# A change to a kernel

A Trainium2 kernel in raw Bass. Each change is traced through the code before it is run; then its result is given, and at the end why.

## The inputs

From the reference program:

~~~python
D_MODEL = 2048
BATCH = 1
SEQ = 512
DEPTH = 1
DEC_BATCH = 8
DEC_SEQ = 8
PAST_LEN = 1024
PAGE_SIZE = 128
N_HEADS = 8
HEAD_DIM = 64
V_DIM = 2 * HEAD_DIM
QK_COLS = N_HEADS * 2 * HEAD_DIM
ATTN_WIDTH = N_HEADS * V_DIM
Q_BLOCK = 128
SUBLN_EPS = 1e-5
MASK_VALUE = -1e30
POOL_WINDOWS = (2, 4, 8, 16)
N_POOL_GROUPS = len(POOL_WINDOWS)
POOL_WIDTH = D_MODEL // 2
POOL_GROUP_DIM = POOL_WIDTH // N_POOL_GROUPS
POOL_STATE = max(POOL_WINDOWS) - 1
N_BRANCHES = 2
GATE_COLS = N_BRANCHES * D_MODEL
IN_COLS = 2 * QK_COLS + ATTN_WIDTH + POOL_WIDTH + GATE_COLS
PEER_HEADS = 8
PEER_KEYS = 128
PEER_EXPERTS = PEER_KEYS * PEER_KEYS
PEER_HALF = 128
PEER_QDIM = 2 * PEER_HALF
PEER_TOPK = 16
PEER_BLOCK = 128
NORM_EPS = 1e-6
kernel_name = "diffattn_pool_peer_hybrid_step"
~~~

The reference program's inputs, by name, type and shape:

~~~text
x_prompt: float32 [1, 512, 2048]
x_sample: float32 [8, 8, 2048]
cache_k: float32 [1, 80, 128, 8, 2, 64]
cache_v: float32 [1, 80, 128, 8, 128]
state_pool: float32 [1, 8, 15, 1024]
page_table: int32 [8, 8]
norm1_g: float32 [1, 2048]
w_in: float32 [1, 2048, 8192]
b_gate: float32 [1, 4096]
lambda_q1: float32 [1, 64]
lambda_k1: float32 [1, 64]
lambda_q2: float32 [1, 64]
lambda_k2: float32 [1, 64]
subln_g: float32 [1, 128]
w_attn_branch: float32 [1, 1024, 2048]
pool_w: float32 [1, 4, 256, 256]
pool_scale: float32 [1, 1024]
w_pool_branch: float32 [1, 1024, 2048]
w_out: float32 [1, 2048, 2048]
norm2_g: float32 [1, 2048]
w_peer_q: float32 [1, 2048, 2048]
peer_sub_keys: float32 [1, 8, 2, 128, 128]
peer_u: float32 [1, 16384, 2048]
peer_v: float32 [1, 16384, 2048]
norm_f_g: float32 [2048]
~~~

## The kernel

This version passes the check below. Parts that the changes do not touch are left out, as marked.

~~~python
import math
import numpy as np
import concourse.bass as bass
from concourse import mybir
from contextlib import ExitStack
F = mybir.dt.float32
R = mybir.dt.float32r
I32 = mybir.dt.int32
U32 = mybir.dt.uint32
ALU = mybir.AluOpType
ACT = mybir.ActivationFunctionType
AX = mybir.AxisListType
P = 128
D = 2048
KD = D // P
SEQ, DB, DT = 512, 8, 8
NS = DB * DT
T = SEQ + NS
TH = T // 2
TB = 5
H, HD, VD = 8, 64, 128
PAGES = 8
POOLW, PSTATE = 1024, 15
WINDOWS = (2, 4, 8, 16)
PH, PK, TOPK = 8, 128, 16
# ... lines 26 to 28 left out
T_P, T_Q, T_K, T_V, T_G = 0, 8, 16, 24, 32
N_IN = 64
QUARTERS = 4
N_BR, N_OUT, N_PQ = 16, 16, 16
G_BR = N_IN
G_OUT = G_BR + N_BR
G_PQ = G_OUT + N_OUT
G_U = G_PQ + N_PQ
N_W = G_U
N_U = PK
NTOK_G = 8
SEL_TILES = 6
G_FIRST = SEL_TILES * TB
TV = 384
N_SP = T - TV
N_G = TV // NTOK_G
GB = 64
SP_BLOCKS = ((0, 32, 3), (32, 16, 43))
N_BATCH = sum(nb for _, nb, _ in SP_BLOCKS)
SP_PAIR = {pair + i * 6 // 5: first + i for first, nb, pair in SP_BLOCKS for i in range(nb)}
SP_LAST = {pair + (nb - 1) * 6 // 5: k for k, (_, nb, pair) in enumerate(SP_BLOCKS)}
N_PAIR = N_U // 2
# ... lines 51 to 59 stand in the diff
H_EARLY = PK * GB // T
COLS = 4
V_LAG = 20
# ... lines 63 to 68 left out
def hybrid_step(nc, x_prompt, x_sample, cache_k, cache_v, state_pool, page_table, norm1_g, w_in, b_gate,
# ... lines 70 to 73 left out
    with ctx:
        ctx.enter_context(nc.allow_non_contiguous_dma("columns of gains and biases"))
        BASE = (nc.sbuf_base + 63) // 64 * 64
        U = KD * T * 4
        A_ACT, A_MAIN = 0, 2 * U
        A_RING = 3 * U
        A_CONST = A_RING + 6 * KD * P * 4
        A_X = A_CONST + 4352
        class Region:
            def __init__(self, at, end):
                self.at, self.end = BASE + at, BASE + end
            def __call__(self, name, shape, dt=F):
                size = int(np.prod(shape[1:])) * 4
                t = nc.alloc_sbuf_tensor_at(name, shape, dt, offset=self.at)
                self.at += (size + 31) // 32 * 32
                assert self.at <= self.end, (name, self.at - self.end)
                return t
        END = nc.sbuf_usable_end // 32 * 32 - BASE
        r = Region(A_ACT, A_MAIN)
# ... lines 93 to 106 stand in the diff
        w_lo = [r(f"w_lo{s}", [P, KD, P], R) for s in range(2)]
        r = Region(A_CONST, A_X)
        ident = r("ident", [P, P])
        ones = r("ones", [P, P])
        masks_at = r.at - BASE
        mask_diag = r("mask_diag", [P, P])
        mask_new = r("mask_new", [P, 112])
        iota_at = r.at - BASE
        iota_f = r("iota_f", [P, P])
# ... lines 116 to 124 left out
        page_rows = r("page_rows", [P, DB * PAGES], U32)
        col_i = r("col_i", [P, 5], I32)
        col_f = r("col_f", [P, 10])
        lam_v = r("lam_v", [P, 4])
        lam_c = r("lam_c", [P, 2])
# ... lines 130 to 135 stand in the diff
        v_nat = r("v_nat", [P, TB, H * VD])
        pT = r("pT", [P, 8, T])
        k_stage = r("k_stage", [P, TB, P])
        r = Region(A_MAIN, A_RING)
        x_in = [r(f"x_in{tb}", [P, D]) for tb in range(4)]
        xt_out = [Region(A_MAIN + s * D * 4, A_RING)(f"xt_out{s}", [P, KD, P]) for s in range(2)]
# ... lines 142 to 188 left out
        iaT = r("iaT", [P, T])
        ibT = r("ibT", [P, T])
        gT = r("gT", [P, T])
# ... lines 192 to 194 left out
        q_ev = r("q_ev", [P, 2, T])
# ... lines 196 to 203 left out
        tp = r("tp", [P, PH, TOPK], U32)
        tpa = r("tpa", [P, 2, PH * TOPK], U32)
        tpf = r("tpf", [P, 2, PH * TOPK])
        oh = r("oh", [P, PH * TOPK, 16])
# ... lines 208 to 215 stand in the diff
        turned = [Region(A_MAIN + PK * GB * 4, A_RING)("turned0", [P, KD // 2, P]), Region(END - 4096, END)("turned1", [P, KD // 2, P])]
        r = Region(A_ACT, A_MAIN)
        v_hi = [r(f"v_hi{s}", [P, D], R) for s in range(4)]
        v_lo = [r(f"v_lo{s}", [P, D], R) for s in range(4)]
        r = Region(A_RING, A_CONST)
        v_raw = [r(f"v_raw{s}", [P, D]) for s in range(2)]
# ... lines 222 to 229 left out
        a_back = [r(f"a_back{s}", [P, TV]) for s in range(2)]
        g_back = [r(f"g_back{s}", [P, TV]) for s in range(2)]
        e_gate = r("e_gate", [P, N_SP])
# ... lines 233 to 243 left out
        pair = [ctx.enter_context(nc.psum_tensor(f"pair{i}", [P, 2, 512], F)) for i in range(2)]
        quad = ctx.enter_context(nc.psum_tensor("quad", [P, 4, 512], F))
        pair += [quad[:, 2 * i:2 * i + 2, :] for i in range(2)]
        def halves(n):
            return pair[n][:, :, 0:TH]
        def as_halves(t):
            return t.rearrange("p (a t) -> p a t", a=2)
        xT_dram = nc.dram_tensor("xT_dram", [KD, P, T], F).ap()
        hT_dram = nc.dram_tensor("hT_dram", [KD, P, T], F).ap()
# ... lines 253 to 263 stand in the diff
        def sem(name):
            return ctx.enter_context(nc.semaphore(name))
        const_in = sem("const_in")
# ... lines 267 to 275 left out
        hi_done, lo_done, tile_done = sem("hi_done"), sem("lo_done"), sem("tile_done")
# ... lines 277 to 282 left out
        pool_out = sem("pool_out")
# ... lines 284 to 293 left out
        NORMS = ("n1", "sub", "n2", "nf")
        sq_done, n_sqrt = ({k: sem(f"{n}_{k}") for k in NORMS} for n in ("sq_done", "n_sqrt"))
        sq_used, n_var, n_val = ({k: sem(f"{n}_{k}") for k in NORMS[1:]} for n in ("sq_used", "n_var", "n_val"))
        n_hi, n_lo = ({k: sem(f"{n}_{k}") for k in NORMS[:3]} for n in ("n_hi", "n_lo"))
        back_in = [sem(f"back_in{s}") for s in range(4)]
        merged_sum, mg_hi, mg_lo = sem("merged_sum"), sem("mg_hi"), sem("mg_lo")
        sk_in = [sem(f"sk_in{s}") for s in range(2)]
        sk_tmm, sk_tev, q_evd, sc_mm, sc_ev, top_done = (
            sem(n) for n in ("sk_tmm", "sk_tev", "q_evd", "sc_mm", "sc_ev", "top_done"))
        gx_in, gx_exp, sel_done, sel_tmm, sel_tev = (
            sem(n) for n in ("gx_in", "gx_exp", "sel_done", "sel_tmm", "sel_tev"))
        hT_saved, hT_back = [sem(f"hT_saved{s}") for s in range(2)], sem("hT_back")
        oh_v, gm_mm, gm_ev = (sem(n) for n in ("oh_v", "gm_mm", "gm_ev"))
        h_spread = sem("h_spread")
        gm_out = [sem(f"gm_out{s}") for s in range(2)]
        u_turn, u_hi, u_lo, a_done, a_gelu = (sem(n) for n in ("u_turn", "u_hi", "u_lo", "a_done", "a_gelu"))
        h_placed = [sem(f"h_placed{s}") for s in range(2)]
        a_out = [sem(f"a_out{s}") for s in range(2)]
        e_wval, e_mm, e_taken, e_turned, e_added = (sem(n) for n in ("e_wval", "e_mm", "e_taken", "e_turned", "e_added"))
        ag_in = [sem(f"ag_in{s}") for s in range(2)]
# ... lines 314 to 336 left out
        def raw_count(g):
            n = sum(1 if m < G_BR else 2 if m < G_OUT else 1 if m < G_PQ else NQ for m in range(g % 2, g + 1, 2))
            return 16 * n
        U_RAW = [raw_count(N_W - 2 + s) for s in range(2)]
        V_RAW = [U_RAW[s] + 16 * NQ * N_U // 2 for s in range(2)]
        h_mm, H_MM, h_ev, H_EV, h_saved, H_SAVED = xr_mm, TB, xr_ev, 2 * TB, pool_out, 16 * (2 + DB)
        h_in, H_IN = x_loaded[0:H_RING], 32
# ... lines 344 to 350 stand in the diff
            return [COLS * first + nb * j + b - first for j in range(COLS)], b - first
        def value_parts(n):
            return first_hi[n] if n < 2 else v_hi[n % 4], first_lo if n == 0 else v_lo[n % 4]
# ... lines 354 to 360 left out
        def page_of(n):
            bp, i = divmod(n, 2 * PAGES)
            half, i = divmod(i, PAGES)
# ... lines 364 to 377 left out
        def weight_views(i, bb):
            o = 2 * DT * bb
            if i < 4:
                half, s_ = divmod(i, 2)
# ... lines 382 to 397 left out
        def _(sp):
# ... lines 399 to 421 left out
            for g in range(2, G_U):
# ... lines 423 to 430 left out
                if T_G <= g - 3 < N_IN:
                    n = g - 3 - T_G
                    sp.wait_ge(out_act, 8 + n + 1)
                    sp.dma_start(gate_dram[n], tmp[:, n % 2, :]).then_inc(gate_out[n % 2], 16)
            def load_u(n, s):
                for q in range(NQ):
                    ds = slice(q * KD * QR, (q + 1) * KD * QR)
                    src = u_tiles[:, :, n, ds] if isinstance(n, int) else u_tiles[:, :, bass.ds(n, 1), ds].rearrange("c e a d -> c e (a d)")
                    sp.dma_start(w_raw[s][quadrant(q), :, :].rearrange("p k c -> p (k c)").rearrange("p (e d) -> p e d", e=NQ),
# ... lines 440 to 446 stand in the diff
            load_u(0, 0)
            load_u(1, 1)
# ... lines 449 to 485 stand in the diff
            sp.wait_ge(top_done, N_PQ + 3)
            for s in range(2):
                sp.wait_ge(a_out[s], 16)
                load_weights(s)
            sp.wait_ge(u_turn, 2 * N_U - 2)
            load_v(0)
            store_gelu(N_U - 3)
            sp.wait_ge(u_turn, 2 * N_U)
            load_v(1)
            store_gelu(N_U - 2)
            sp.wait_ge(u_lo, 2 * N_U)
# ... lines 497 to 516 left out
        def _(pool):
# ... lines 518 to 565 left out
            def gather(dst, cache, b, g_, s):
                n = b * PAGES + g_
                pool.indirect_dma_start(out=dst[:, :], out_offset=None, in_=cache,
                                        in_offset=bass.IndirectOffsetOnAxis(ap=page_rows[:, n:n + 1], axis=0)
# ... lines 570 to 600 left out
            for n in range(N_BR):
                if n >= 2:
                    pool.wait_ge(merged_sum, n - 1)
                pool.dma_start(back[:, n % 2, :], gate_dram[n]).then_inc(back_in[n % 2], 16)
                pool.dma_start(back[:, 2 + n % 2, :], gate_dram[KD + n]).then_inc(back_in[2 + n % 2], 16)
            for s in range(2):
                pool.wait_ge(xT_saved[s], 16 * (3 - s))
            for m in range(N_OUT):
# ... lines 609 to 612 left out
                pool.dma_start(back[:, m % 2, :], xT_dram[m]).then_inc(back_in[m % 2], 16)
            pool.wait_ge(out_dve, 24 + N_OUT)
            for t in range(N_PQ):
# ... lines 616 to 645 stand in the diff
                                            in_offset=bass.IndirectOffsetOnAxis(ap=e_row[:, t:t + 1], axis=0)
                                            ).then_inc(e_in[b % 2][j], 16)
# ... lines 648 to 653 stand in the diff
                else:
                    g.memset(e_w[b % 2][:, :, :], 0.0).then_inc(e_wval, 1)
                    pool.wait_ge(e_wval, 2 * b + 1)
                g.tensor_tensor(e_w[b % 2][:, :, c], e_act[:, at], e_gate[:, at], ALU.mult).then_inc(e_wval, 1)
            pool.wait_ge(top_done, N_PQ + 3)
            pool.wait_ge(acc_ps, KD)
            for s in range(2):
# ... lines 661 to 666 stand in the diff
            for b in range(N_BATCH):
                pool.wait_ge(e_mm, b + 1)
                if b + 2 < N_BATCH:
                    weigh(b + 2)
# ... lines 671 to 679 stand in the diff
            act.dma_start(g_row[:, :], norm1_g.broadcast_to([P, D])).then_inc(g_in, 16)
            def spread(tb):
                w = tokens(tb)
                act.wait_ge(x_loaded[tb], 16)
                a.activation(x_junk[0:w, :], x_in[tb][0:w, :], ACT.Square, accum_out=x_stat[0:w, tb:tb + 1]).then_inc(sq_done["n1"], 1)
# ... lines 685 to 687 left out
                a.activation(x_stat[0:w, TB + tb:TB + tb + 1], x_stat[0:w, tb:tb + 1], ACT.Sqrt,
                             bias=x_stat[0:w, 3 * TB:], scale=1.0 / D).then_inc(n_sqrt["n1"], 1)
# ... lines 690 to 694 left out
            def split_hi(g):
# ... lines 696 to 698 left out
                a.copy(w_hi[g % 2][:, :, :], w_raw[g % 2][:, :, :]).then_inc(hi_done, 1)
# ... lines 700 to 710 left out
            def root(key, n):
                act.wait_ge(n_var[key], n)
# ... lines 713 to 720 stand in the diff
                act.wait_ge(nat_mm, i + 1)
                if i < 8:
                    if i:
                        act.wait_ge(k_out, 32 * i)
                    dst, c = k_stage, 0
                else:
                    if i == 8:
                        act.wait_ge(pw_mm, 8)
                        act.wait_ge(pool_out, 16 * (2 + DB))
                    dst, c = v_nat, (i - 8) * P
                a.copy(dst[:, 0:4, c:c + P], pair[2][:, 0, :].rearrange("p (b c) -> p b c", c=P)).then_inc(nat_ev, 1)
                a.copy(dst[0:NS, 4, c:c + P], pair[2][0:NS, 1, 0:P]).then_inc(nat_ev, 1)
# ... lines 733 to 785 left out
            for u in range(4 * H):
# ... lines 787 to 792 left out
                for c in range(2):
                    a.activation(pp[u % 2][:, c, 0:nk], pair[3 * (u % 2)][:, c, 0:nk], ACT.Exp,
                                 bias=p_stat[:, u % 2, 2 + c:3 + c],
                                 accum_out=p_stat[:, u % 2, 4 + c:5 + c]).then_inc(pa_exp, 1)
# ... lines 797 to 822 left out
            def exponents(bp):
                act.wait_ge(sa_max, bp + 1)
                for s_ in range(2):
                    a.activation(sp_[:, s_, :], sp_[:, s_, :], ACT.Exp, bias=s_stat[:, 2 + s_:3 + s_],
                                 accum_out=s_stat[:, 4 + s_:5 + s_]).then_inc(sa_exp, 1)
# ... lines 828 to 897 left out
            for t in range(N_PQ):
# ... lines 899 to 904 left out
                a.copy(skT[:, t % 2, :], pair[2 + t % 2][:, 1, P:2 * P]).then_inc(sk_tev, 1)
# ... lines 906 to 908 left out
            def u_high(n, s, first=False):
                for i in range(2):
# ... lines 911 to 913 left out
                    a.copy(w_hi[s][:, 8 * i:8 * i + 8, :], turned[i][:, :, :]).then_inc(u_hi, 1)
            def gelu(n):
# ... lines 916 to 922 stand in the diff
                a.activation(sel[0:w, 2, :], sel[0:w, 2, :], ACT.Exp).then_inc(gx_exp, 1)
            def take_selected(tb):
                w = tokens(tb)
                act.wait_ge(sel_tmm, SEL_AT[tb] + 1)
# ... lines 927 to 944 stand in the diff
            for n in range(N_U - 1):
                u_high(n + 1, (n + 1) % 2, n == 0)
                q, i = divmod(n, SEL_TILES)
                if q < TB and i == SEL_TILES - 1:
                    gate_exp(SEL_ORDER[q])
# ... lines 950 to 956 stand in the diff
                    take_gates(group_of(n))
            def value_high(n):
# ... lines 959 to 961 left out
                a.copy(value_parts(n)[0][:, :], v_raw[n % 2][:, :]).then_inc(v_hid, 1)
            def weight_high(n):
                act.wait_ge(wx_val, n + 1)
                a.copy(weight_parts(n)[0][:, :], weighed(n)[:, :]).then_inc(wx_hid, 1)
            def take_expert_sums(k):
# ... lines 967 to 980 stand in the diff
                    value_high(2 * p + 3)
                    weight_high(2 * p + 2)
# ... lines 983 to 985 left out
            act.wait_ge(wx_val, N_U)
            for k in range(KD):
                act.wait_ge(acc_done, (N_U // 2 - 1) * KD + k + 1)
# ... lines 989 to 999 left out
        def _(dve):
            v = nc.vector
            count = [0]
            def link(*ops):
                for op in ops:
                    op.then_inc(chain, 1)
                count[0] += len(ops)
                dve.wait_ge(chain, count[0])
# ... lines 1008 to 1035 left out
            def take_x(tb):
                w = tokens(tb)
                for i in range(2):
                    dve.wait_ge(n_hi["n1"], 2 * tb + i + 1)
                    at = slice(tb * P, tb * P + w)
# ... lines 1041 to 1064 left out
            def variance(key, n, ps, width, eps):
                dve.wait_ge(sq_used[key], n)
                v.tensor_scalar(as_halves(rstd[:, :]), halves(ps), 1.0 / width, eps, ALU.mult, ALU.add).then_inc(n_var[key], 1)
            def inverse(key, n):
                dve.wait_ge(n_sqrt[key], n)
                link(v.reciprocal(rstd[:, :], rstd[:, :]))
            def norm_value(key, src, gain, c):
                if c >= 2:
                    dve.wait_ge(n_lo[key], c - 1)
# ... lines 1074 to 1081 stand in the diff
                    norm_value(key, k, gains[:, k:k + 1], k)
                    if k:
                        norm_lo(key, k - 1, k - 1)
                norm_lo(key, KD - 1, KD - 1)
# ... lines 1086 to 1121 left out
            for t in range(T_G):
# ... lines 1123 to 1138 left out
                if T_Q + 2 <= t < T_Q + 10:
                    g, part = divmod(t - T_Q - 2, 2)
# ... lines 1141 to 1192 left out
            def queries(bp):
                for bb in range(2):
                    at = SEQ + (2 * bp + bb) * DT
# ... lines 1196 to 1204 left out
            def row_maxima(bp):
                at = 48 - 16 * bp
# ... lines 1207 to 1305 left out
            def best(t):
# ... lines 1307 to 1316 left out
                op.then_inc(top_done, 1)
            for t in range(N_PQ):
                dve.wait_ge(tile_done, G_PQ + t + 1)
                if G_PQ + t + 2 < G_U:
# ... lines 1321 to 1328 stand in the diff
                if i == 0:
                    dve.wait_ge(raw_in[s], (n - s) * (8 * NQ) + (16 * NQ + U_RAW[s]))
                raw = w_raw[s][:, :, :].rearrange("p k c -> p (k c)").rearrange("p (e k r) -> p e k r", e=NQ, r=QR)
                v.transpose(turned[i][:, :, :].rearrange("p k (e c) -> p e k c", c=QR), raw[:, :, 8 * i:8 * i + 8, :]).then_inc(u_turn, 1)
            def u_low(n, s, i, last=False):
                dve.wait_ge(u_hi, n * 2 + (i + 1))
                v.tensor_sub(w_lo[s][:, 8 * i:8 * i + 8, :], turned[i][:, :, :],
                             w_hi[s][:, 8 * i:8 * i + 8, :].bitcast(F)).then_inc(u_lo, 1)
# ... lines 1337 to 1383 left out
            def expert_rows(tb):
                at = slice(tb * P, tb * P + tokens(tb))
# ... lines 1386 to 1388 left out
            for q, tb in enumerate(SEL_ORDER):
# ... lines 1390 to 1421 left out
                sel_gate_out(tb, w)
                if 1 <= q <= 2:
# ... lines 1424 to 1437 stand in the diff
                dve.wait_ge(h_spread, i + 1)
# ... lines 1439 to 1445 stand in the diff
                    u_low(n + 1, (n + 1) % 2, part, n + 1 == N_U - 1)
                    if g is not None:
                        one_hots(g, part)
# ... lines 1449 to 1455 stand in the diff
                v.tensor_sub(lo[:, :], v_raw[n % 2][:, :], hi[:, :].bitcast(F)).then_inc(v_lod, 1)
            def weigh(n):
                dve.wait_ge(ag_in[n % 2], 32 * (n // 2 + 1))
                if n >= 2:
                    dve.wait_ge(wx_lod, n - 1)
                v.tensor_tensor(weighed(n)[:, :], a_back[n % 2][:, :], g_back[n % 2][:, :], ALU.mult).then_inc(wx_val, 1)
            def weight_low(n):
                dve.wait_ge(wx_hid, n + 1)
                hi, lo = weight_parts(n)
                v.tensor_sub(lo[:, :], weighed(n)[:, :], hi[:, :].bitcast(F)).then_inc(wx_lod, 1)
            def take_sum(p, d):
                dve.wait_ge(acc_ps, p * KD + d + 1)
                v.tensor_add(main[:, d, 0:TV], bank(d), main[:, d, 0:TV]).then_inc(acc_done, 1)
            def add_expert_sums(k):
                first, nb, _ = SP_BLOCKS[k]
                at = TV + COLS * first
# ... lines 1472 to 1524 left out
        def _(pe):
            m_ = nc.tensor.matmul
            def tr(out, in_):
                n = in_.shape[0]
                return nc.tensor.transpose(out, in_, ident[0:n, 0:n])
# ... lines 1530 to 1551 left out
            def tile(whi, wlo, out, ks=range(KD), wait=None, starts=True, ends=True):
                ks = list(ks)
                for k in ks:
                    if wait:
                        wait(k)
                    for i, (w, x) in enumerate(((whi, act_hi), (whi, act_lo), (wlo, act_hi))):
                        for hf in range(2):
                            op = m_(pair[out][:, hf, 0:TH], w[:, k, :], x[:, k, hf * TH:(hf + 1) * TH],
                                    start=(starts and k == ks[0] and i == 0), stop=(ends and k == ks[-1] and i == 2))
                return op
# ... lines 1562 to 1576 left out
            def first_tiles(g, key):
                pe.wait_ge(lo_done, g + 2)
                for k in range(KD):
                    pe.wait_ge(n_lo[key], k + 1)
                    op = tile(w_hi[0], w_lo[0], 0, [k], starts=(k == 0), ends=(k == KD - 1))
                    if k == KD - 1:
                        op.then_inc(tile_done, 1)
                    if k % 2:
                        tile(w_hi[1], w_lo[1], 1, [k // 2], starts=(k == 1), ends=False)
                tile(w_hi[1], w_lo[1], 1, range(KD // 2, KD), starts=False).then_inc(tile_done, 1)
# ... lines 1587 to 1722 left out
            def turn_weights(bp, i):
# ... lines 1724 to 1727 left out
                if i < 4:
                    half, s_ = divmod(i, 2)
                    for g in range(4):
                        at = (4 * half + g) * P
# ... lines 1732 to 1818 left out
            for t in range(N_OUT):
# ... lines 1820 to 1823 left out
                tile(w_hi[g % 2], w_lo[g % 2], t % 2,
                     wait=(lambda k: pe.wait_ge(mg_lo, k + 1)) if t == 0 else None).then_inc(tile_done, 1)
            pe.wait_ge(out_dve, 24 + N_OUT)
            pe.wait_ge(sq_done["n2"], 1)
            sum_squares("n2", mtmp[:, 1, :])
            pe.wait_ge(n_var["n2"], 1)
            def key_scores(t):
                pe.wait_ge(q_evd, t + 1)
# ... lines 1832 to 1834 left out
                for tb in range(TB):
                    w = tokens(tb)
# ... lines 1837 to 1867 stand in the diff
                tr(pair[2 + t % 2][:, 1, P:2 * P], sk_raw[:, t % 2, :]).then_inc(sk_tmm, 1)
                if t:
                    key_scores(t - 1)
            key_scores(N_PQ - 1)
            def expert_tile(n, hooks):
                if n >= 2:
                    pe.wait_ge(a_gelu, n - 1)
                for k in range(KD):
                    if k % 8 == 0:
# ... lines 1877 to 1884 stand in the diff
                pe.wait_ge(h_in[i % H_RING], H_IN + 16 * (i // H_RING + 1))
                if i:
                    pe.wait_ge(dot_done, DOT + i)
                for c in range(4):
# ... lines 1889 to 1901 stand in the diff
                q = SEL_AT[tb]
                pe.wait_ge(sel_done, q + 1)
                if q:
                    pe.wait_ge(sel_tev, 3 * q)
# ... lines 1906 to 1908 left out
            def gate_matrix(g):
                pe.wait_ge(oh_v, g + 1)
                if g:
                    pe.wait_ge(gm_ev, g)
# ... lines 1913 to 1920 stand in the diff
            for n in range(N_U):
                expert_tile(n, {(3, 11)[x]: (lambda i=i: spread_h(i)) for x, i in enumerate(dots_of(n))})
# ... lines 1923 to 1936 stand in the diff
                if b and first:
                    pe.wait_ge(e_added, 2)
                for j in range(COLS):
                    pe.wait_ge(e_in[b % 2][j], 16 * (b // 2 + 1) + E_IN[b % 2][j])
# ... lines 1941 to 1998 left out
def kernel(**inputs):
# ... lines 2000 to 2005 left out
    for name in _INS:
        a = _np.ascontiguousarray(inputs[name])
        arrays[f"in_{name}_dram"] = a
        args.append(nc.dram_tensor(f"in_{name}_dram", a.shape, _mybir.dt.from_np(a.dtype), kind="ExternalInput").ap())
    for i, shape in enumerate(_OUTS):
        args.append(nc.dram_tensor(f"out_{i}_dram", shape, _mybir.dt.float32, kind="ExternalOutput").ap())
# ... lines 2012 to 2014 left out
~~~

## The check

Each version is built for the chip and then run in the instruction-level simulator with its race detector on. The run must end, and the outputs must be finite and agree with the reference within bounds. A version can fail by a data race, a semaphore race, a deadlock, NaN or inf, wrong values, a read of memory that it has not written, or a refusal by the build. The simulator fills memory that was never written with NaN and refuses most reads of bytes that still belong to an earlier tile. The race detector takes semaphore waits and drains, with what follows from them, as order. Queue order serves between TensorE's matmuls and transposes, except in the row-tile case below; on another engine it does not order a compute instruction's write after an earlier compute instruction's read, whatever the distance. It also counts as data races, when nothing orders them, two engines on one PSUM bank and 32-partition quadrant, reads included; two matmuls from different row tiles of one tiling mode into one bank and quadrant; and two Pool instructions in which different Q7 cores both read or both write the same 16 partitions, the cores being counted from each operand's start partition. A wait on an engine's compute instruction covers its earlier compute instructions. Most reads of SBUF or PSUM bytes last written under another tensor's name are refused, padding included.

## Change 1, to the kernel above

~~~diff
--- before.py
+++ after.py
@@ -51,9 +51,13 @@
 SEL_ORDER = (3, 4, 0, 1, 2)
 SEL_AT = {tb: q for q, tb in enumerate(SEL_ORDER)}
 DOT_TILE = G_FIRST + 1
-U_RING, H_RING = 3, 2
+TU = 448
+N_SU = T - TU
+N_CELL = TU - TV
+U_RING, H_RING = 2, 1
 def dots_of(n):
-    return [2 * (n - DOT_TILE) + x for x in range(2)] if 0 <= n - DOT_TILE < N_SP // 2 else []
+    n -= DOT_TILE
+    return list(range(4 * n // 3, 4 * (n + 1) // 3)) if 0 <= n < 3 * N_SU // 4 else []
 def group_of(n):
     return (n - DOT_TILE) // 2 if 0 <= n - DOT_TILE < 2 * N_G and (n - DOT_TILE) % 2 == 0 else None
 NQ, QR = 4, 32
@@ -93,14 +97,7 @@
         act_hi = r("act_hi", [P, KD, T], R)
         act_lo = r("act_lo", [P, KD, T], R)
         main = Region(A_MAIN, A_RING)("main", [P, KD, T])
-        r = Region(A_ACT, A_MAIN)
-        h2_hi = [r("h2_hi", [P, KD, TV], R)]
-        h2_lo = [r("h2_lo", [P, KD, TV], R)]
-        u_rows = [Region(r.at - BASE + i * D * 4, A_MAIN)(f"u_rows{i}", [P, D]) for i in range(U_RING)]
-        h2_hi.append(r("h2s_hi", [P, KD, N_SP], R))
-        h2_lo.append(r("h2s_lo", [P, KD, N_SP], R))
-        r = Region(A_MAIN, A_RING)
-        h_nat = [r(f"h_nat{b}", [P, 2, D]) for b in range(2)]
+        h_nat = Region(A_MAIN, A_RING)("h_nat", [P, 2, D])
         r = Region(A_RING, A_CONST)
         w_raw = [r(f"w_raw{s}", [P, KD, P]) for s in range(2)]
         w_hi = [r(f"w_hi{s}", [P, KD, P], R) for s in range(2)]
@@ -130,6 +127,7 @@
         r = Region(A_X, END)
         e_act = Region(masks_at, iota_at)("e_act", [P, N_SP])
         ones_r = Region(iota_at + P * 4, A_X)("ones_r", [2, P], R)
+        e_cell = Region(iota_at + P * 4, A_X)("e_cell", [P, N_CELL], U32)
         e_row = Region(pages_at, A_X)("e_row", [P, N_SP], U32)
         tmp = r("tmp", [P, 2, T])
         rstd = r("rstd", [P, T])
@@ -208,8 +206,9 @@
         sel = r("sel", [P, 3, PH * TOPK])
         ssum = r("ssum", [P, 2, PH])
         r = Region(x2, END)
-        one_i = [r(f"one_i{s}", [P, NTOK_G, PK]) for s in range(2)]
-        gate_j = [r(f"gate_j{s}", [P, NTOK_G, PK]) for s in range(2)]
+        one_i = r("one_i", [P, NTOK_G, PK])
+        gate_j = r("gate_j", [P, NTOK_G, PK])
+        u_rows = [r(f"u_rows{i}", [P, D]) for i in range(U_RING)]
         h_row = [r(f"h_row{s}", [2, D], R) for s in range(H_RING)]
         assert r.at - BASE <= END - 4096
         gmat = Region(A_MAIN, A_RING)("gmat", [P, PK, GB])
@@ -253,11 +252,12 @@
         pool_dram = nc.dram_tensor("pool_dram", [8, P, T], F).ap()
         gate_dram = nc.dram_tensor("gate_dram", [32, P, T], F).ap()
         gmat_dram = nc.dram_tensor("gmat_dram", [P, PK, TV], F).ap()
-        gelu_dram = nc.dram_tensor("gelu_dram", [N_U, P, TV], F).ap()
+        gelu_dram = nc.dram_tensor("gelu_dram", [N_U, P, TU], F).ap()
         ck = cache_k.rearrange("l n s h c d -> (l n s) (h c d)")
         cv = cache_v.rearrange("l n s h e -> (l n s) (h e)")
         u_tiles = peer_u.rearrange("l (e c j) d -> (l c) e j d", c=QR, j=PK)
-        h_dram = nc.dram_tensor("h_dram", [N_SP, 2, D], F).ap()
+        gelu_cells = gelu_dram.rearrange("j i t -> (j i t)").unsqueeze(1)
+        h_dram = nc.dram_tensor("h_dram", [N_SU, 2, D], F).ap()
         u_rows_dram = peer_u.rearrange("l e d -> (l e) d")
         v_rows = peer_v.rearrange("l e d -> (l e) d")
         v_tiles = peer_v.rearrange("l (i j) d -> (l i) j d", j=PK)
@@ -344,7 +344,8 @@
         dot_done, DOT = x_scaled, 2 * TB
         u_row_in, e_in = kp_in[0:U_RING], (vp_in, kp_in)
         U_IN = 16 * DB * PAGES // K_RING
-        E_IN = [[U_IN] * COLS, [U_IN + 16 * (N_SP // U_RING) * (j < U_RING) for j in range(COLS)]]
+        E_IN = [[U_IN] * COLS, [U_IN + 16 * (N_SU // U_RING) * (j < U_RING) for j in range(COLS)]]
+        CELLS_IN = [16 * (2 + 8 + (8 if s < 2 else 0)) for s in range(4)]
         def batch_tokens(b):
             k = 0 if b < SP_BLOCKS[1][0] else 1
             first, nb, _ = SP_BLOCKS[k]
@@ -440,7 +441,7 @@
                                  src).then_inc(raw_in[s], 16)
             def store_gelu(n):
                 sp.wait_ge(a_gelu, n + 1)
-                sp.dma_start(gelu_dram[n], tmp[:, n % 2, 0:TV]).then_inc(a_out[n % 2], 16)
+                sp.dma_start(gelu_dram[n], tmp[:, n % 2, 0:TU]).then_inc(a_out[n % 2], 16)
             def load_h(i):
                 sp.dma_start(h_row[i % H_RING][:, :].bitcast(F), h_dram[i]).then_inc(h_in[i % H_RING], 16)
             sp.wait_ge(lo_done, N_W)
@@ -449,37 +450,50 @@
             for n in range(2, 4):
                 sp.wait_ge(u_turn, 2 * (n - 1))
                 load_u(n, n % 2)
+            def load_h_after(i):
+                if i + H_RING < N_SU:
+                    sp.wait_ge(h_spread, i + 1)
+                    load_h(i + H_RING)
+            def store_gates(m, piece):
+                t = slice(m % 2 * GB // 2, (m % 2 + 1) * GB // 2)
+                j = slice(piece * PK // 4, (piece + 1) * PK // 4)
+                sp.wait_ge(gm_ev, 4 * (m + 1))
+                sp.dma_start(gmat_dram[:, j, m * GB // 2:(m + 1) * GB // 2], gmat[:, j, t]).then_inc(gm_out[m % 2], 16)
             for n in range(N_U - 4):
                 if n:
                     store_gelu(n - 1)
                 if n == DOT_TILE:
-                    sp.wait_ge(h_saved, H_SAVED + 32)
+                    sp.wait_ge(h_saved, H_SAVED + 16)
                     sp.wait_ge(sel_tev, 3 * TB)
                     for i in range(H_RING):
                         load_h(i)
                 for i in dots_of(n)[0:1]:
-                    if i + H_RING < N_SP:
-                        sp.wait_ge(h_spread, i + 1)
-                        load_h(i + H_RING)
+                    load_h_after(i)
                 sp.wait_ge(u_turn, 2 * (n + 3))
                 load_u(n + 4, n % 2)
                 for i in dots_of(n)[1:2]:
-                    if i + H_RING < N_SP:
-                        sp.wait_ge(h_spread, i + 1)
-                        load_h(i + H_RING)
+                    load_h_after(i)
+                m, piece = divmod(n - DOT_TILE - 8, 8)
+                if 0 <= m and piece % 2 == 0:
+                    store_gates(m, piece // 2)
             for n in range(N_U - 4, N_U - 2):
                 store_gelu(n - 1)
                 for i in dots_of(n):
-                    if i + H_RING < N_SP:
-                        sp.wait_ge(h_spread, i + 1)
-                        load_h(i + H_RING)
+                    load_h_after(i)
+                m, piece = divmod(n - DOT_TILE - 8, 8)
+                if piece % 2 == 0:
+                    store_gates(m, piece // 2)
+            for i in dots_of(N_U - 2):
+                load_h_after(i)
+            for piece in range(4):
+                store_gates(11, piece)
             def load_v(n):
                 sp.dma_start(v_raw[n % 2][:, :], v_tiles[:, n, :]).then_inc(raw_in[n % 2], 16)
             def load_weights(n):
-                sp.dma_start(a_back[n % 2][:, :], gelu_dram[n]).then_inc(ag_in[n % 2], 16)
+                sp.dma_start(a_back[n % 2][:, :], gelu_dram[n][:, 0:TV]).then_inc(ag_in[n % 2], 16)
                 sp.dma_start(g_back[n % 2][:, :], gmat_dram[:, n, :]).then_inc(ag_in[n % 2], 16)
             for s in range(2):
-                sp.wait_ge(gm_out[s], 32 * (TV // GB))
+                sp.wait_ge(gm_out[s], 64 * (TV // GB))
             for s in range(2):
                 sp.wait_ge(hT_saved[s], 16 * N_OUT // 2)
             sp.dma_start(main[:, 0:H_EARLY, :], hT_dram[0:H_EARLY].rearrange("k p t -> p k t")).then_inc(hT_back, 16)
@@ -616,30 +630,28 @@
                 if t >= 2:
                     pool.wait_ge(sk_tmm, t - 1)
                 pool.dma_start(sk_raw[:, t % 2, :], peer_sub_keys[0, t // 2, t % 2]).then_inc(sk_in[t % 2], 16)
-            for b, w in enumerate((P, N_SP - P)):
-                pool.wait_ge(h_ev, H_EV + 4 * (b + 1))
-                pool.dma_start(h_dram[b * P:b * P + w], h_nat[b][0:w, :, :]).then_inc(h_saved, 16)
+            pool.wait_ge(h_ev, H_EV + 4)
+            pool.dma_start(h_dram, h_nat[:, :, :]).then_inc(h_saved, 16)
             def gather_u(i):
-                if i in (0, P):
-                    pool.wait_ge(top_done, N_PQ + 1 + i // P)
+                if i in (0, TV + P - TU):
+                    pool.wait_ge(top_done, N_PQ + (1 if i == 0 else 2))
+                at = N_CELL + i
                 pool.indirect_dma_start(out=u_rows[i % U_RING][:, :], out_offset=None, in_=u_rows_dram,
-                                        in_offset=bass.IndirectOffsetOnAxis(ap=e_row[:, i:i + 1], axis=0)
+                                        in_offset=bass.IndirectOffsetOnAxis(ap=e_row[:, at:at + 1], axis=0)
                                         ).then_inc(u_row_in[i % U_RING], 16)
-            def store_gates(b, half):
-                t = slice(half * GB // 2, (half + 1) * GB // 2)
-                to = slice(b * GB + half * GB // 2, b * GB + (half + 1) * GB // 2)
-                pool.wait_ge(gm_ev, (2 * b + half + 1) * (GB // 2 // NTOK_G))
-                for j in range(0, PK, PK // 2):
-                    pool.dma_start(gmat_dram[:, j:j + PK // 2, to], gmat[:, j:j + PK // 2, t]).then_inc(gm_out[half], 16)
+            pool.wait_ge(sel_tev, 3 * TB)
             for i in range(U_RING):
                 gather_u(i)
-            for n in range(DOT_TILE, N_U):
-                for i in dots_of(n):
-                    if i + U_RING < N_SP:
-                        pool.wait_ge(dot_done, DOT + i + 1)
-                        gather_u(i + U_RING)
-                if group_of(n - 1) is not None and group_of(n - 1) % 4 == 3:
-                    store_gates(*divmod(group_of(n - 1) // 4, 2))
+            for i in range(N_SU - U_RING):
+                pool.wait_ge(dot_done, DOT + i + 1)
+                gather_u(i + U_RING)
+            def gather_cells(b):
+                for t in batch_tokens(b)[0]:
+                    if t >= N_CELL:
+                        break
+                    pool.indirect_dma_start(out=e_act[:, t:t + 1], out_offset=None, in_=gelu_cells,
+                                            in_offset=bass.IndirectOffsetOnAxis(ap=e_cell[:, t:t + 1], axis=0)
+                                            ).then_inc(back_in[b % 4], 16)
             def gather_rows(b):
                 for j, t in enumerate(batch_tokens(b)[0]):
                     pool.indirect_dma_start(out=e_rows[b % 2 * COLS + j][:, :], out_offset=None, in_=v_rows,
@@ -648,6 +660,8 @@
             def weigh(b):
                 ts_, c = batch_tokens(b)
                 at = slice(ts_[0], ts_[-1] + 1, ts_[1] - ts_[0])
+                if b < SP_BLOCKS[1][0]:
+                    pool.wait_ge(back_in[b % 4], CELLS_IN[b % 4] + 32 * (b // 4 + 1))
                 if b >= 2:
                     _, last = batch_tokens(b - 2)
                     g.memset(e_w[b % 2][:, :, last], 0.0).then_inc(e_wval, 1)
@@ -661,6 +675,8 @@
                 pool.wait_ge(a_out[s], 16 * N_U // 2)
             for b in range(2):
                 gather_rows(b)
+            for b in range(4):
+                gather_cells(b)
             pool.wait_ge(a_gelu, N_U + 1)
             for b in range(2):
                 weigh(b)
@@ -671,9 +687,11 @@
                     if b + 2 == SP_BLOCKS[0][1] + 1:
                         pool.wait_ge(e_turned, 2)
                     gather_rows(b + 2)
+                if b + 4 < N_BATCH:
+                    gather_cells(b + 4)
             pool.wait_ge(k_out, 32 * H)
             pool.wait_ge(v_out, 32)
-            pool.wait_ge(pool_out, 16 * (2 + DB) + 32)
+            pool.wait_ge(pool_out, 16 * (2 + DB) + 16)
         @block.scalar
         def _(act):
             a = nc.scalar
@@ -713,8 +731,7 @@
                 a.activation(rstd[:, :], rstd[:, :], ACT.Sqrt).then_inc(n_sqrt[key], 1)
             def norm_hi(key, dst, c):
                 act.wait_ge(n_val[key], c + 1)
-                a.copy(h2_hi[0][:, dst, :], tmp[:, c % 2, 0:TV])
-                a.copy(h2_hi[1][:, dst, :], tmp[:, c % 2, TV:T]).then_inc(n_hi[key], 1)
+                a.copy(act_hi[:, dst, :], tmp[:, c % 2, :]).then_inc(n_hi[key], 1)
             act.wait_ge(lam_dots, 1)
             a.activation(lam_v[:, 2:4], lam_v[:, 0:2], ACT.Exp).then_inc(lam_exp, 1)
             def take_rows(i):
@@ -916,7 +933,7 @@
                 act.wait_ge(a_done, n + 1)
                 if n >= 2:
                     act.wait_ge(a_out[n % 2], 16 * (n // 2))
-                a.activation(tmp[:, n % 2, 0:TV], pair[0][:, n % 2, 0:TV], ACT.Gelu).then_inc(a_gelu, 1)
+                a.activation(tmp[:, n % 2, 0:TU], pair[0][:, n % 2, 0:TU], ACT.Gelu).then_inc(a_gelu, 1)
             def gate_exp(tb):
                 w = tokens(tb)
                 act.wait_ge(gx_in, SEL_AT[tb] + 1)
@@ -927,18 +944,17 @@
                 for i, dst in enumerate((iaT, ibT, gT)):
                     a.copy(dst[:, tb * P:tb * P + w], pair[1][:, 0, i * P:i * P + w]).then_inc(sel_tev, 1)
             def take_h(r):
-                b, x, half = r // 4, r // 2 % 2, r % 2
-                w = (P, N_SP - P)[b]
+                x, half = divmod(r, 2)
                 act.wait_ge(h_mm, H_MM + r + 1)
-                a.copy(h_nat[b][0:w, x, :].rearrange("t (q k r) -> t k q r", q=NQ, r=QR)[:, 8 * half:8 * half + 8, :, :],
-                       pair[2 + r % 2][0:w, :, :].rearrange("t a (k q r) -> t (a k) q r", q=NQ, r=QR)).then_inc(h_ev, 1)
+                a.copy(h_nat[:, x, :].rearrange("t (q k r) -> t k q r", q=NQ, r=QR)[:, 8 * half:8 * half + 8, :, :],
+                       pair[2 + r % 2][:, :, :].rearrange("t a (k q r) -> t (a k) q r", q=NQ, r=QR)).then_inc(h_ev, 1)
             def take_gates(g):
                 t0 = g % (GB // NTOK_G) * NTOK_G
                 act.wait_ge(gm_mm, g + 1)
                 if g == 0:
-                    act.wait_ge(h_saved, H_SAVED + 32)
+                    act.wait_ge(h_saved, H_SAVED + 16)
                 if g % 4 == 0 and g >= 8:
-                    act.wait_ge(gm_out[g // 4 % 2], 32 * (g // 8))
+                    act.wait_ge(gm_out[g // 4 % 2], 64 * (g // 8))
                 a.copy(gmat[:, :, t0:t0 + NTOK_G].rearrange("p j (a t) -> p j a t", a=2),
                        pair[1][:, :, :].rearrange("p a (t j) -> p j a t", j=PK)).then_inc(gm_ev, 1)
             u_high(0, 0, True)
@@ -950,7 +966,7 @@
                 gelu(n)
                 if 1 <= q <= TB and i == (1 if q < TB else 0):
                     take_selected(SEL_ORDER[q - 1])
-                if n < 4:
+                if n < 2:
                     take_h(2 * n)
                     take_h(2 * n + 1)
                 if group_of(n) is not None:
@@ -967,14 +983,14 @@
                 act.wait_ge(e_mm, sum(nb for _, nb, _ in SP_BLOCKS[0:k + 1]))
                 for i in range(2):
                     a.copy(e_rows[7][:, i * D // 2:(i + 1) * D // 2], pair[2 + i][:, :, :].rearrange("p a c -> p (a c)")).then_inc(e_taken, 1)
-            act.wait_ge(h_spread, N_SP)
+            act.wait_ge(h_spread, N_SU)
             weight_high(0)
             weight_high(1)
             value_high(0)
             value_high(1)
             gelu(N_U - 1)
-            act.wait_ge(dot_done, DOT + N_SP)
-            a.activation(e_act[:, :], e_act[:, :], ACT.Gelu).then_inc(a_gelu, 1)
+            act.wait_ge(dot_done, DOT + N_SU)
+            a.activation(e_act[:, N_CELL:], e_act[:, N_CELL:], ACT.Gelu).then_inc(a_gelu, 1)
             for p in range(N_PAIR):
                 if p + 1 < N_PAIR:
                     value_high(2 * p + 2)
@@ -1074,8 +1090,7 @@
                 v.scalar_tensor_tensor(tmp[:, c % 2, :], main[:, src, :], gain, rstd[:, :], ALU.mult, ALU.mult).then_inc(n_val[key], 1)
             def norm_lo(key, dst, c):
                 dve.wait_ge(n_hi[key], c + 1)
-                v.tensor_sub(h2_lo[0][:, dst, :], tmp[:, c % 2, 0:TV], h2_hi[0][:, dst, :].bitcast(F))
-                v.tensor_sub(h2_lo[1][:, dst, :], tmp[:, c % 2, TV:T], h2_hi[1][:, dst, :].bitcast(F)).then_inc(n_lo[key], 1)
+                v.tensor_sub(act_lo[:, dst, :], tmp[:, c % 2, :], act_hi[:, dst, :].bitcast(F)).then_inc(n_lo[key], 1)
             def norm_all(key, gains):
                 inverse(key, 1)
                 for k in range(KD):
@@ -1321,8 +1336,7 @@
                     split_lo(G_PQ + t + 2)
                 if t >= 2:
                     dve.wait_ge(sc_mm, t - 1)
-                v.tensor_copy(q_ev[:, t % 2, 0:TV], pair[t % 2][:, 0, 0:TV])
-                v.tensor_copy(q_ev[:, t % 2, TV:T], pair[t % 2][:, 1, 0:N_SP]).then_inc(q_evd, 1)
+                v.tensor_copy(as_halves(q_ev[:, t % 2, :]), halves(t % 2)).then_inc(q_evd, 1)
                 if 0 < t < N_PQ - 1:
                     best(t - 1)
             def turn(n, s, i):
@@ -1424,14 +1438,14 @@
                     expert_rows(SEL_ORDER[q - 1])
             def one_hots(g, part):
                 if part == 0:
-                    if g >= 2:
-                        dve.wait_ge(gm_mm, g - 1)
-                    if g == 0:
+                    if g:
+                        dve.wait_ge(gm_mm, g)
+                    else:
                         dve.wait_ge(sel_tev, 3 * TB)
                 for n in range(part * 4, part * 4 + 4):
                     t = g * NTOK_G + n
-                    v.tensor_scalar(one_i[g % 2][:, n, :], iota_f[:, :], iaT[:, t:t + 1], None, ALU.is_equal)
-                    op = v.tensor_scalar(gate_j[g % 2][:, n, :], iota_f[:, :], ibT[:, t:t + 1], gT[:, t:t + 1], ALU.is_equal, ALU.mult)
+                    v.tensor_scalar(one_i[:, n, :], iota_f[:, :], iaT[:, t:t + 1], None, ALU.is_equal)
+                    op = v.tensor_scalar(gate_j[:, n, :], iota_f[:, :], ibT[:, t:t + 1], gT[:, t:t + 1], ALU.is_equal, ALU.mult)
                 if part == 1:
                     op.then_inc(oh_v, 1)
             def dot(i):
@@ -1439,7 +1453,7 @@
                 dve.wait_ge(u_row_in[i % U_RING], U_IN + 16 * (i // U_RING + 1))
                 v.tensor_tensor_reduce(out=u_rows[i % U_RING][:, :], in0=quad[:, :, :].rearrange("p a c -> p (a c)"),
                                        in1=u_rows[i % U_RING][:, :], scale=1.0, scalar=0.0, op0=ALU.mult, op1=ALU.add,
-                                       accum_out=e_act[:, i:i + 1]).then_inc(dot_done, 1)
+                                       accum_out=e_act[:, N_CELL + i:N_CELL + i + 1]).then_inc(dot_done, 1)
             for n in range(G_FIRST, N_U - 1):
                 g = group_of(n)
                 for part in range(2):
@@ -1449,7 +1463,12 @@
                     for i in dots_of(n)[part:part + 1]:
                         dot(i)
             dve.wait_ge(gm_mm, N_G)
-            v.tensor_copy(e_gate[:, :], gT[:, TV:T]).then_inc(top_done, 1)
+            cell, col = iaT[:, 0:N_CELL], iaT[:, N_CELL:2 * N_CELL]
+            link(v.scalar_tensor_tensor(cell, ibT[:, TV:TU], float(P), iaT[:, TV:TU], ALU.mult, ALU.add),
+                 v.tensor_scalar_add(col, iota_f[:, 0:N_CELL], float(TV)),
+                 v.tensor_copy(e_gate[:, :], gT[:, TV:T]))
+            dve.wait_ge(h_spread, N_SU)
+            v.scalar_tensor_tensor(e_cell[:, :], cell, float(TU), col, ALU.mult, ALU.add).then_inc(top_done, 1)
             def value_low(n):
                 dve.wait_ge(v_hid, n + 1)
                 hi, lo = value_parts(n)
@@ -1837,31 +1856,13 @@
                     op = m_(pair[2 + t % 2][0:w, tb // 4, (tb % 4) * P:(tb % 4 + 1) * P],
                             q_ev[:, t % 2, tb * P:tb * P + w], skT[:, t % 2, :], start=True, stop=True)
                 op.then_inc(sc_mm, 1)
-            def query_part(t, k, starts, ends):
-                for i, (w, x) in enumerate(((w_hi, h2_hi), (w_hi, h2_lo), (w_lo, h2_hi))):
-                    for part, nt in enumerate((TV, N_SP)):
-                        op = m_(pair[t % 2][:, part, 0:nt], w[t % 2][:, k, :], x[part][:, k, :],
-                                start=(starts and i == 0), stop=(ends and i == 2))
-                return op
-            pe.wait_ge(lo_done, G_PQ + 2)
-            for k in range(KD):
-                pe.wait_ge(n_lo["n2"], k + 1)
-                op = query_part(0, k, k == 0, k == KD - 1)
-                if k == KD - 1:
-                    op.then_inc(tile_done, 1)
-                if k % 2:
-                    query_part(1, k // 2, k == 1, False)
-            for k in range(KD // 2, KD):
-                op = query_part(1, k, False, k == KD - 1)
-            op.then_inc(tile_done, 1)
+            first_tiles(G_PQ, "n2")
             for t in range(N_PQ):
                 g = G_PQ + t
                 if t >= 2:
                     pe.wait_ge(lo_done, g + 1)
                     pe.wait_ge(q_evd, t - 1)
-                    for k in range(KD):
-                        op = query_part(t, k, k == 0, k == KD - 1)
-                    op.then_inc(tile_done, 1)
+                    tile(w_hi[g % 2], w_lo[g % 2], t % 2).then_inc(tile_done, 1)
                 pe.wait_ge(sk_in[t % 2], 16 * (t // 2 + 1))
                 if t >= 2:
                     pe.wait_ge(sc_ev, 2 * (t - 1))
@@ -1877,8 +1878,8 @@
                         pe.wait_ge(u_lo, n * 2 + 1 + k // 8)
                     if k in hooks:
                         hooks[k]()
-                    for i, (w, x) in enumerate(((w_hi, h2_hi), (w_hi, h2_lo), (w_lo, h2_hi))):
-                        op = m_(pair[0][:, n % 2, 0:TV], w[n % 2][:, k, :], x[0][:, k, :],
+                    for i, (w, x) in enumerate(((w_hi, act_hi), (w_hi, act_lo), (w_lo, act_hi))):
+                        op = m_(pair[0][:, n % 2, 0:TU], w[n % 2][:, k, :], x[:, k, 0:TU],
                                 start=(k == 0 and i == 0), stop=(k == KD - 1 and i == 2))
                 op.then_inc(a_done, 1)
             def spread_h(i):
@@ -1889,13 +1890,12 @@
                     op = m_(quad[:, c, :], ones_r[:, :], h_row[i % H_RING][:, c * 512:(c + 1) * 512], start=True, stop=True)
                 op.then_inc(h_spread, 1)
             def turn_h(r):
-                b, x, half = r // 4, r // 2 % 2, r % 2
-                w = (P, N_SP - P)[b]
+                x, half = divmod(r, 2)
                 if r >= 2:
                     pe.wait_ge(h_ev, H_EV + r - 1)
                 for k in range(8):
-                    op = tr(pair[2 + r % 2][0:w, k // 4, k % 4 * P:(k % 4 + 1) * P],
-                            (h2_hi, h2_lo)[x][1][:, 8 * half + k, b * P:b * P + w].bitcast(F))
+                    op = tr(pair[2 + r % 2][:, k // 4, k % 4 * P:(k % 4 + 1) * P],
+                            (act_hi, act_lo)[x][:, 8 * half + k, TU:T].bitcast(F))
                 op.then_inc(h_mm, 1)
             def turn_selected(tb):
                 w = tokens(tb)
@@ -1913,8 +1913,8 @@
                 else:
                     pe.wait_ge(sel_tev, 3 * TB)
                 for n in range(NTOK_G):
-                    op = m_(pair[1][:, n // 4, n % 4 * PK:(n % 4 + 1) * PK], one_i[g % 2][:, n, :],
-                            gate_j[g % 2][:, n, :], start=True, stop=True)
+                    op = m_(pair[1][:, n // 4, n % 4 * PK:(n % 4 + 1) * PK], one_i[:, n, :],
+                            gate_j[:, n, :], start=True, stop=True)
                 op.then_inc(gm_mm, 1)
             pe.wait_ge(sc_ev, 2 * N_PQ)
             pe.wait_ge(q_evd, N_PQ)
@@ -1923,14 +1923,14 @@
                 q, i = divmod(n, SEL_TILES)
                 if 1 <= q <= TB and i == (1 if q < TB else 0):
                     turn_selected(SEL_ORDER[q - 1])
-                if n < 4:
+                if n < 2:
                     turn_h(2 * n)
                     turn_h(2 * n + 1)
                 if group_of(n) is not None:
                     gate_matrix(group_of(n))
             pe.wait_ge(a_gelu, N_U - 1)
             pe.wait_ge(gm_ev, N_G)
-            pe.wait_ge(dot_done, DOT + N_SP)
+            pe.wait_ge(dot_done, DOT + N_SU)
             def expert_sums(b):
                 pe.wait_ge(e_wval, b * 2 + 2)
                 first = b in (x[0] for x in SP_BLOCKS)
~~~

### Trace

1. The diff in order.
 - Constants: TU=448, N_SU=128, N_CELL=64; rings U 3→2, H 2→1; `dots_of` gives four dots per three tiles.
 - Buffers: h2_* replaced by act_hi/act_lo; `h_nat` single; `u_rows` moved to x2; `one_i`, `gate_j` single; `e_cell` over `ones_r`.
 - DRAM: gelu_dram to TU columns, `gelu_cells`, h_dram to 128.
 - Counts: E_IN, CELLS_IN.
 - SP: `load_h_after`, `store_gates` moved here in four pieces.
 - Pool: one h store, new `gather_u` loop, `gather_cells`, a `back_in` wait in `weigh`.
 - ACT: norm_hi, gelu width, take_h, take_gates waits, Gelu on e_act[:, 64:].
 - DVE: norm_lo, q_ev copy, one_hots, dot column, index arithmetic.
 - PE: `first_tiles`/`tile`, TU-wide expert tiles, turn_h.

2. Trip counts. `dots_of(31)`=[0], (32)=[1], (33)=[2,3]; (124)=[124], (125)=[125], (126)=[126,127]. All 128 appear once, at most two per tile, matching hooks (3, 11). The DVE loop ends at n=126, so the last dots are included.

3. Is x2 still big enough? Before: 4·4096 + 2·8192 = 32768. After: 2·4096 + 2·8192 + 8192 = 32768. The END-4096 assertion meets the same number.

4. Does one h_row deadlock? Tile 33: `load_h_after(2)` waits h_spread 3, raised at k=3, and loads row 3 before SP waits on u_turn; the k=11 hook needs row 3 plus dot_done DOT+3, raised by DVE part 0. At the tail, n=124 and 125 load rows 125 and 126, and `dots_of(N_U - 2)` loads 127 after h_spread 127. PE tile 126 needs a_gelu 125, which gelu(124) raises, and gelu(124) needs the store of tile 122, which SP issued at n=123. No cycle.

5. Gate stores. m=0 pieces go at n=39,41,43,45; group 3 is evacuated at ACT n=37. m=10 goes at 119,121,123,125, the last in the second loop; m=11 after it, gm_ev 48. Group 8 (n=47) waits gm_out[0] ≥ 64, four pieces of m=0; group 44 waits 64·5, the pieces of m=1,3,5,7,9. The total 64·6 matches the last SP wait. No m=2 store can issue before that ACT wait, so the increments are unambiguous.

6. Single one_i. `dve.wait_ge(gm_mm, g)` means group g-1 has been multiplied, two tiles earlier; PE's gate_matrix(g) waits oh_v. This closes both directions.

7. u_rows in x2: who used those bytes? Pool waits sel_tev 3·TB before the first gather, the same condition that one_hots and h_row used there. Ring reuse waits dot_done. Index columns: e_row[:, 64+i]; the first 64 dots use columns 64..127 (tb 3, top_done +1), i=64 waits top_done +2. Dot writes e_act[:, 64+i].

8. Later users of x2: ACT waits only h_spread before weight_high. Could that meet dot(127) in u_rows? weight_high waits wx_val from a DVE operation following ag_in, whose load follows top_done N_PQ+3, a DVE instruction after all dots. The chain covers the dots. `e_gate` is copied by DVE with no wait on dot_done; if its hidden address fell in u_rows this would be unordered. The start of its region is left out, and only its old guard, gm_mm, is visible, so nothing printed shows an overlap.

9. act_hi/act_lo under the value buffers. v_hi/v_lo span 65536 bytes of A_ACT. value_high(2) comes after gelu(127), which waits a_done 128, so PE has finished; value_low(2) follows v_hid. v_lo[1] starts at 40960, inside the old live h2_lo too (24576..49152), so its guard had to exist. The old u_rows bytes 49152..73728 are now act_lo, live to tile 127. Do first_hi/first_lo lie there? Their lines are left out; this stays open but is not shown.

10. Norm and query path. n_val, n_hi, n_lo order each column; `first_tiles` waits n_lo and lo_done as the removed block did and raises tile_done twice. 288 columns per half fit one bank. q_ev is copied from both halves. Expert tiles use 448 fp32 of 512.

11. h transposes: r=0..3 over n<2, banks of pair 2 and 3, act[:, 8·half+k, 448:576], 128×128. h_ev reaches H_EV+4, one store, +16; the ACT, SP and final Pool waits all say +16. The h_nat bytes become gmat only after that wait. The first spread into quad follows h_in, hence h_ev.

12. Cell index. gelu_dram is [j, i, t]; cell = ib·128+ia, e_cell = cell·448 + 384 + column. The largest is 16383·448+447 = 7340031, below 2^24, the exactness bound the Trainium skill's Vector engine page gives. iaT[:, 0:128] was read by one_hots; gm_mm N_G follows oh_v, closing write-after-read. `link` orders cell and col before the last operation. e_cell takes 256 of the 512 bytes of ones_r; PE's last read is closed by h_spread 128. Earlier tenants of the columns were already overwritten in partitions 0–1 by ones_r; e_row coexisted with ones_r.

13. Cell gathers. tokens are 32j+b, so j=0,1 lie below 64: two gathers, 32 counts per batch for b<32; later batches start at 128 and break at once. Pool first waits top_done +3 and a_out 1024 each, so index and gelu data have landed; the Trainium skill's DMA page makes the full semaphore count the proof of landing. Batch b+4 shares a semaphore with b, but is issued after weigh(b) waited. Counts: N_BR gives 8 on each of four, N_OUT gives 8 more on s<2; the constant 2 concerns an earlier use in left-out lines. Columns 0..63 receive already-activated values and ACT applies Gelu only to 64 onward, so none is activated twice.

14. Remaining counts: kp_in[0:2] gets 64 gathers each, as E_IN adds; vp_in is unaffected. store_gelu and a_out alternation are unchanged. top_done +3 needs tile 126's second spread, which needs only stores already issued by SP, so SP's wait before store_gelu(125) does not close a cycle.

15. Weighing: every printed access has a closing line. The riskiest new access is the cell gather into e_act, closed by the a_out and top_done waits and by `CELLS_IN` in weigh. What remains is unseen placement (first_hi, e_gate) and one unseen count; a race is the likeliest failure there. The forecast is a pass.

Verdict before the run: it passes the check (chance of passing: 70 in 100).

### Result

The version passed the check. It also gave the right result on a Trainium2 chip.

## Why change 1 passed

A near version failed with a data race:

~~~text
RaceCondition: Single-core race (core 0)
WRITE(gmat_dram) without proper synchronization with prior op WRITE(gmat_dram) that updates gm_out0 to 384, but this WRITE only waited on gm_out0 >= 352. Both are SDMA packets (numbered per (queue, engine) ring, over the whole run, in the order their producers registered them): prior is packets on HWDGE queue of SP (qSPDynamicHW) engines 0,1,2,3,4,5,6,7,8,9,10,11,12,13,14,15 (#1038 on engine 0); current is packets on HWDGE queue of SP (qSPDynamicHW) engines 0,1,2,3,4,5,6,7,8,9,10,11,12,13,14,15 (#1039 on engine 0): same ring (engine 0), but no packet from #1038 up to (not including) #1039 carr [cut]
[cut]
~~~

From that version to this one:

~~~diff
--- before.py
+++ after.py
@@ -484,6 +484,6 @@
                 if piece % 2 == 0:
                     store_gates(m, piece // 2)
-            for piece in range(3, 4):
-                store_gates(10, piece)
+            for i in dots_of(N_U - 2):
+                load_h_after(i)
             for piece in range(4):
                 store_gates(11, piece)
~~~

The fragile place is the tail of SP's program, where the printed gate pieces and the rows of the one-slot `h_row` must each be issued exactly once. With `DOT_TILE` 31, n=125 gives `divmod(86, 8)` = (10, 6), so the second loop already issues `store_gates(10, 3)`. After it only `store_gates(11, piece)` remains. The pieces of even m add 6·4·16 = 384 to `gm_out[0]`, which is exactly what `64 * (TV // GB)` waits for.

The near version ran `for piece in range(3, 4): store_gates(10, piece)` at that point, writing the same slice of `gmat_dram` a second time. Its only wait, `gm_ev` 44, says nothing about the first write. The message fits: the prior write takes `gm_out0` to 384, and the later one is covered only to 352, on the same SP ring. The Trainium skill's DMA page states the rule: a DMA is not ordered after the write of an earlier one on the same queue, and only the full completion count shows that this write has landed.

The replacing lines also issue `load_h_after(126)`, which loads row 127. `dots_of(125)` loads row 126, so without them the second spread of tile 126 would wait on `h_in[0]` for ever (inferred: the near version lacks them too, but its printed message names only the race). The dots' other accesses hold by `u_row_in`, `dot_done` and `h_spread`.

The trace in hindsight. Steps 4 and 5 decided it: row 127 is loaded from `dots_of(N_U - 2)`, and the pieces of m=10 go once each at n=119, 121, 123 and 125. Steps 8 and 9 rested on left-out lines, the addresses of `e_gate`, `first_hi` and `first_lo`; step 13 took the constant 2 in `CELLS_IN` from unseen uses, and step 12 the earlier tenants of the `ones_r` columns. The simulator pass settles these for the checker, and the right result on the chip agrees.

To carry over. When a change moves stores into a software-pipelined loop with a peeled tail, list which (block, piece) and which ring row each trip and the tail issue, so that none is repeated or missing; one queue does not by itself order a repeated DMA write to the same bytes.
